# A change to a kernel

A Trainium2 kernel in raw Bass. Each change is traced through the code before it is run; then its result is given, and at the end why.

## The inputs

From the reference program:

~~~python
D_MODEL = 1024
BATCH = 1
SEQ = 512
DEPTH = 2
DEC_BATCH = 8
DEC_SEQ = 16
PAST_LEN = 256
CHUNK = 64
Q_BLOCK = 128
N_A = DEPTH // 2
N_B = DEPTH - N_A
SB_HEADS = 16
SB_HEAD_DIM = D_MODEL // SB_HEADS
SB_WIDTH = SB_HEADS * SB_HEAD_DIM
DA_HEADS = 8
DA_HEAD_DIM = D_MODEL // (2 * DA_HEADS)
DA_V_DIM = 2 * DA_HEAD_DIM
DA_WIDTH = DA_HEADS * DA_V_DIM
DA_QK_WIDTH = DA_HEADS * 2 * DA_HEAD_DIM
ROT_DIM = DA_HEAD_DIM // 4
ROPE_THETA = 500000.0
NORM_EPS = 1e-6
MASK_VALUE = -1e30
kernel_name = "yoco_stickbreak_diffattn_stream_step"
_drawn_inputs = setup_inputs
def setup_inputs(seed: int = 0) -> dict:
    key = jax.random.key(seed)
    ks = jax.random.split(key, 32)
    f32 = jnp.float32
    D = D_MODEL
    sd = D ** -0.5
    def nrm(k, shape, s=1.0):
        return jax.random.normal(k, shape, f32) * s
    def gain(k, shape):
        return 1.0 + 0.05 * jax.random.normal(k, shape, f32)
    return {
        "x_prompt": nrm(ks[0], (BATCH, SEQ, D)),
        "x_sample": nrm(ks[1], (DEC_BATCH, DEC_SEQ, D)),
        "c_prompt": nrm(ks[2], (BATCH, D)),
        "c_sample": nrm(ks[3], (DEC_BATCH, D)),
        "cache_a_k": nrm(ks[4], (N_A, DEC_BATCH, PAST_LEN, SB_HEADS, SB_HEAD_DIM)),
        "cache_a_v": nrm(ks[5], (N_A, DEC_BATCH, PAST_LEN, SB_HEADS, SB_HEAD_DIM)),
        "cache_b_k": nrm(ks[6], (DEC_BATCH, PAST_LEN, DA_HEADS, 2, DA_HEAD_DIM)),
        "cache_b_v": nrm(ks[7], (DEC_BATCH, PAST_LEN, DA_HEADS, DA_V_DIM)),
        "ln_pre_a": gain(ks[8], (N_A, D)),
        "ln_post_a": gain(ks[9], (N_A, D)),
        "mod_w_a": nrm(ks[10], (N_A, D, 3 * D), sd),
        "mod_b_a": nrm(ks[11], (N_A, 3 * D), 0.02),
        "w_in_a": nrm(ks[12], (N_A, D, 4 * SB_WIDTH), sd),
        "w_out_a": nrm(ks[13], (N_A, SB_WIDTH, D), SB_WIDTH ** -0.5),
        "ln_kv": gain(ks[14], (D,)),
        "mod_w_kv": nrm(ks[15], (D, 2 * D), sd),
        "mod_b_kv": nrm(ks[16], (2 * D,), 0.02),
        "w_kv_b": nrm(ks[17], (D, DA_QK_WIDTH + DA_WIDTH), sd),
        "ln_pre_b": gain(ks[18], (N_B, D)),
        "ln_post_b": gain(ks[19], (N_B, D)),
        "mod_w_b": nrm(ks[20], (N_B, D, 3 * D), sd),
        "mod_b_b": nrm(ks[21], (N_B, 3 * D), 0.02),
        "w_in_b": nrm(ks[22], (N_B, D, DA_QK_WIDTH + DA_WIDTH), sd),
        "w_out_b": nrm(ks[23], (N_B, DA_WIDTH, D), DA_WIDTH ** -0.5),
        "lambda_q1": nrm(ks[24], (N_B, DA_HEAD_DIM), 0.1),
        "lambda_k1": nrm(ks[25], (N_B, DA_HEAD_DIM), 0.1),
        "lambda_q2": nrm(ks[26], (N_B, DA_HEAD_DIM), 0.1),
        "lambda_k2": nrm(ks[27], (N_B, DA_HEAD_DIM), 0.1),
        "subln_b": gain(ks[28], (N_B, DA_V_DIM)),
    }
def setup_inputs(seed=0):
    import zlib
    import numpy as np
    out = dict(_drawn_inputs(seed))
    spreads = {}
    factors = {'mod_b_kv': 2.701, 'lambda_q1': 5.746, 'lambda_k1': 8.0}
    for name, (base, spread) in spreads.items():
        noise = np.random.default_rng([zlib.crc32(name.encode()), seed]).standard_normal(out[name].shape)
        drawn = base * np.exp(spread * noise) if base else spread * noise
        out[name] = __import__('jax').numpy.asarray(drawn.astype(out[name].dtype))
    for name, factor in factors.items():
        out[name] = (out[name] * factor).astype(out[name].dtype)
    return out
~~~

## The kernel

This version passes the check below. Parts that the changes do not touch are left out, as marked.

~~~python
import math
from contextlib import ExitStack
import numpy as np
import concourse.bass as bass
from concourse import mybir
from concourse.alu_op_type import AluOpType as ALU
F32 = mybir.dt.float32
BF16 = mybir.dt.bfloat16
F32R = mybir.dt.float32r
ACT = mybir.ActivationFunctionType
AX = mybir.AxisListType
P = 128
D = 1024
KT = D // P
SEQ = 512
NT = SEQ // P
NSEQ = 8
NEW = 16
TT = NT + 1
# ... lines 20 to 22 left out
KEYS = PAST + NEW
PAIRS = 8
HD = 64
NC = 512
ROWS = 1 + NSEQ
SCALE = HD ** -0.5
# ... lines 29 to 65 left out
def build(nc, i, o):
    ctx = ExitStack()
    with ctx:
        def sb(name, shape, dt=F32):
            return ctx.enter_context(nc.sbuf_tensor(name, shape, dt))
        def sem(name):
            return ctx.enter_context(nc.semaphore(name))
# ... lines 73 to 78 left out
        X, RA, RB, RC, RD, KN = (region(20) for _ in range(6))
        WR, RH = region(16), region(5)
# ... lines 81 to 95 left out
        G = [sb(f"gate_{l}", [P, 2, D]) for l in "ab"]
# ... lines 97 to 105 left out
        ss = sb("ss", [P, 2 * TT])
        rstd = sb("rstd", [P, 2 * TT])
        small = sb("small", [P, 64])
        ysq = sb("ysq", [P, 2, TT])
        yvar = sb("yvar", [P, 3, TT])
# ... lines 111 to 120 left out
        xh, h32a = tok(KN), feat(RB)
        kT, qT, gT, v, knat, qnat = feat(RA), feat(RB), feat(RC), tok(RD), tok(KN), tok(RC)
        xh2, hkv32, hb32 = tok(RC), feat(RD), feat(RB)
        kbT, qbT, vb, kbn, qbn, obuf = feat(RA), feat(RB), tok(RD), tok(KN), tok(X), tok(X)
        ysb = tok(KN)
        junk = [sub(RH, 2 * b, NC) for b in range(2)]
# ... lines 127 to 147 left out
        ps = [ctx.enter_context(nc.psum_tensor(f"bank{b}", [P, NC], F32)) for b in range(8)]
# ... lines 149 to 175 left out
        chunks = [("ak", wa, 2), ("ak", wa, 3), ("av", wa, 4), ("av", wa, 5), ("aq", wa, 0), ("aq", wa, 1),
# ... lines 177 to 179 left out
        SL = 4
        A0, YA, B0, YB = 0, 6, 8, 14
        dst_of = {"ak": knat, "av": v, "aq": qnat, "bk": kbn, "bv": vb, "bq": qbn}
        freed, count = {}, {"act": 0, "dve": 0}
        for ci, (kind, _, _) in enumerate(chunks):
# ... lines 185 to 205 left out
        s_const, s_mask, s_x, s_c, s_vec = sem("const_in"), sem("mask_in"), sem("x_in"), sem("c_in"), sem("vectors_in")
        s_maskb, s_silu_c, s_cz, s_lam, s_lamx = (sem(n) for n in (
            "masks_cast", "silu_c", "c_zeroed", "lambda_dots", "lambda_exp"))
        s_gb, s_first = sem("gate_vectors_in"), [sem(f"first_in{n}") for n in range(4)]
        s_w, s_mw = [sem(f"weights_in{b}") for b in range(2)], [sem(f"mod_weights_in{b}") for b in range(2)]
        s_whi, s_wlo, s_wu = sem("w_high"), sem("w_low"), sem("w_slot_used")
        s_mu, s_macc, s_msum, s_mout, s_mdone = (sem(n) for n in (
            "mod_slot_used", "mod_first_summed", "mod_partial_read", "mod_out", "mod_read"))
# ... lines 214 to 227 stand in the diff
        s_ghi, s_glo, s_g, s_gr = ([sem(f"g_{n}_{l}") for l in "ab"] for n in ("w_high", "w_low", "projected", "read"))
        a_z, a_sig, a_ex, a_mul, a_t, a_at, a_av, a_or = (sem("a_" + n) for n in (
            "z_ready", "sigmoids", "scanned", "a_ready", "t_ready", "at_ready", "o_ready", "o_read"))
        c_kt, c_krA, c_krV, c_q, c_z, c_sig, c_ex, c_mul, c_t, c_at, c_av, c_or, c_ot, c_od = (sem("c_" + n) for n in (
            "k_transposed", "k_read_act", "k_read_dve", "q_staged", "z_ready", "sigmoids", "scanned",
            "a_ready", "t_ready", "at_ready", "o_ready", "o_read", "o_transposed", "o_done"))
        c_k, c_v, c_vn = ([sem(f"c_{n}_in{b}") for b in range(2)] for n in ("k", "v", "vnew"))
        b_s, b_mx, b_nb, b_p, b_rc, b_c1, b_w, b_t, b_wt, b_o, b_or = (sem("b_" + n) for n in (
            "s_ready", "max", "neg_max", "p_ready", "reciprocal", "coefficient", "w_ready", "t_ready",
            "wt_ready", "o_ready", "o_read"))
        (d_kt, d_krA, d_krV, d_q, d_s, d_mx, d_nb, d_p, d_rc, d_rs, d_cm, d_wt, d_wtr, d_o, d_or) = (
            sem("d_" + n) for n in ("k_transposed", "k_read_act", "k_read_dve", "q_staged", "s_ready",
                                    "max", "neg_max", "p_ready", "reciprocal", "row_scale", "combiner", "wt_ready",
                                    "wt_read", "o_ready", "o_read"))
        d_k, d_v, d_vn, d_out = ([sem(f"d_{n}{b}") for b in range(2)] for n in ("k_in", "v_in", "vnew_in", "o_out"))
        s_osq, s_oss, s_ov, s_osr, s_og, s_oin, s_out = (sem(n) for n in (
            "o_squares", "o_sums", "o_var", "o_sqrt", "o_scaled", "o_sample_in", "y_stored"))
        def wait_slot_used(eng, n):
            ci, s = divmod(n, SL)
            if s == SL - 1:
                eng.wait_ge(s_pj, TT * (ci + 1))
            else:
                eng.wait_ge(s_wu, (SL - 1) * ci + s + 1)
        def wait_read(eng, ci, t):
            for e, v_ in freed[ci, t]:
                eng.wait_ge({"act": s_pjA, "dve": s_pjV}[e], v_)
        def wait_chunk_read(eng, ci):
            for t in (TT - 2, TT - 1):
# ... lines 256 to 265 stand in the diff
        for st, groups, banks in STAGES:
            tr_of[st] = []
            for g, grp in enumerate(groups):
                affine = st in ("xa", "xb")
                engines = ["dve"] if (affine and grp[0] == "s") or st == "og" else ["act", "dve"] if st == "xb" \
                    else [("act", "dve")[g % 2]]
                tr_of[st].append((len(uses), grp))
                uses.append((engines, banks[g % len(banks)]))
        def tr_done(n, e):
            return sum(e in u for u, _ in uses[:n + 1])
        def wait_tr_read(eng, n):
            for e in uses[n][0]:
                eng.wait_ge({"act": s_trA, "dve": s_trV}[e], tr_done(n, e))
        def wait_group_read(eng, st, grp):
            wait_tr_read(eng, next(n for n, g in tr_of[st] if g == grp))
        def wait_stage_read(eng, st):
            n = tr_of[st][-1][0]
            for e, s_ in (("act", s_trA), ("dve", s_trV)):
                if tr_done(n, e):
                    eng.wait_ge(s_, tr_done(n, e))
        def tr_dst(dst, grp):
            kind, k = grp
            return dst[:, k, 0:SEQ] if kind == "p" else dst[:, 4 * k:4 * k + 4, SEQ:TOK]
        def tr_bank(n, grp):
            b = ps[uses[n][1]]
            return b[:, :] if grp[0] == "p" else b[:, :].rearrange("p (a n) -> p a n", a=4)
# ... lines 292 to 298 stand in the diff
        for idx in range(len(ALL)):
            beside.setdefault((A0 + 2, idx + 1) if idx < 7 else (A0 + 3, idx - 6), []).append(("ka", idx))
            beside.setdefault((YB - 2, idx // 2), []).append(("kb", idx))
        for idx in range(len(HALVES[0])):
            beside.setdefault((YA - 1, idx + 1), []).append(("q1a", idx))
            beside.setdefault((YB - 1, idx + 3), []).append(("q1b", idx))
# ... lines 305 to 314 stand in the diff
                wait_slot_used(eng, SL * 11 + k // 2)
            else:
                wait_group_read(eng, "og", ("p", k))
        def h_columns(name):
            return slice(0, SEQ if name == "yb" else TOK)
# ... lines 320 to 326 stand in the diff
        block = ctx.enter_context(nc.Block())
        @block.sync
        def _(sp):
            sp.dma_start(cin, i["cT"]).then_inc(s_c, 16)
            sp.dma_start(const[:, :], i["consts"]).then_inc(s_const, 16)
            sp.dma_start(first[0], i["mod_w_a"][0].rearrange("(k p) n -> p k n", p=P)[:, :, 0:NC]).then_inc(s_first[0], 16)
# ... lines 333 to 408 left out
            sp.dma_start(x[:, 0:NT, :], i["x_prompt"].rearrange("b (t p) n -> p (b t) n", p=P)).then_inc(s_xr, 16)
            sp.dma_start(x[:, NT, :], i["x_sample"].rearrange("s q n -> (s q) n")).then_inc(s_xr, 16)
            for n in range(SL * YA + 2, SL * B0 + 2):
# ... lines 412 to 418 stand in the diff
            gates(1, SL * YB)
# ... lines 420 to 459 left out
            load(SL * YB + 2)
            load(SL * YB + 3)
            sp.wait_ge(s_tr, tr_of["og"][-1][0] + 1)
            sp.dma_start(x[:, :, :], x_scratch).then_inc(s_xr, 16)
            for n in range(SL * YB + 4, SL * len(chunks)):
# ... lines 465 to 471 stand in the diff
        @block.gpsimd
        def _(pool):
# ... lines 474 to 484 left out
            def stage_new(s, b, kt_src, q_src, kt_dst, q_dst, done, z_done):
# ... lines 486 to 489 left out
                for n, (dst, src) in enumerate(copies):
                    nc.gpsimd.tensor_copy(dst, src).then_inc(done, 1)
# ... lines 492 to 495 left out
            zero(qb)
# ... lines 497 to 509 stand in the diff
            pool.wait_ge(b_or, HEAD + NT * PAIRS)
            zero(qbb)
            zero(swT[:, :, P:WTW])
# ... lines 513 to 519 stand in the diff
                      *d_out, *s_ghi, *s_gr):
                act.sem_inc(s, HEAD)
            act.wait_ge(s_c, 16)
            act.wait_ge(s_cz, 1)
# ... lines 524 to 541 stand in the diff
                act.wait_ge(s_w[n % 2], 16 * (n // 2 + 1))
                if n >= 2:
                    wait_slot_used(act, n - 2)
                nc.scalar.activation(whl[:, n % 2, 0, :], wraw[n % 2], ACT.Copy).then_inc(s_whi, 1)
            def h_high(name, k):
                split_ready(act, name, k)
                n = h_columns(name)
                nc.scalar.activation(hhi[:, k, n], h_src[name][:, k, n], ACT.Copy).then_inc(s_hhi, 1)
# ... lines 550 to 575 stand in the diff
                n, grp = tr_of[stage][idx]
                if "act" in uses[n][0]:
                    act.wait_ge(s_tr, n + 1)
                    nc.scalar.activation(tr_dst(dst, grp), tr_bank(n, grp), ACT.Copy).then_inc(s_trA, 1)
            def stream(c0, c1, split=1, ahead=0):
                for n in range(SL * c0, SL * c1):
                    if SL * c0 + split <= n + 1 < SL * c1 + ahead:
                        w_high(n + 1)
                    for stage, idx in beside_slot(n):
                        read_group(stage, idx, tr_out[stage])
                    if n % SL == SL - 1:
                        read(n // SL)
                    if n // SL == 11:
                        for k in range(2 * (n % SL), 2 * (n % SL) + 2):
                            h_high("b", k)
            def affine(dst, k, bank, vs):
# ... lines 592 to 598 stand in the diff
                for idx, (n, (kind, k)) in enumerate(tr_of[stage]):
                    if stage == "xa" and idx in (0, 5):
                        act.wait_ge(s_mdone, 2 if idx == 0 else 4)
                    if "act" in uses[n][0]:
                        act.wait_ge(s_tr, n + 1)
                        affine(dst[:, k, 0:SEQ], k, tr_bank(n, (kind, k)), vs)
                    for k_ in split_behind(stage, idx):
                        h_high(name, k_)
                    if stage == "xa" and idx == 4:
                        w_high(2)
            modulate("xa", "xa", h32a, 0)
            stream(A0, YA, 3)
            act.wait_ge(s_stored["ak"], 32)
            def g_high(l, p, b):
                act.wait_ge(s_gw[l][b], (p - b) * 8 + 16)
                act.wait_ge(s_g[l], p * 2 + (HEAD - 2))
                nc.scalar.activation(whl[:, b, 0, :], wraw[b], ACT.Copy).then_inc(s_ghi[l], 1)
            def read_g(l, p, half):
                act.wait_ge(s_g[l], p * 2 + (HEAD + half + 1))
                nc.scalar.activation(gT[:, p, 320 * half:320 * (half + 1)], ps[7][:, 0:320], ACT.Copy).then_inc(s_gr[l], 1)
            wait_chunk_read(act, 5)
            act.wait_ge(s_mdone, len(tasks))
            def sig(p, u):
# ... lines 622 to 625 left out
                nc.scalar.activation(stay[:, u % 4, 0:w], ps[u % 4][:, 0:w], ACT.Sigmoid, scale=-SCALE).then_inc(a_sig, 1)
# ... lines 627 to 669 left out
            def sample_a(s, b, more, silus=()):
# ... lines 671 to 683 left out
                nc.scalar.activation(so[:, b], ps[6][:, 0:2 * P], ACT.Copy).then_inc(c_or, 1)
# ... lines 685 to 693 left out
            w_high(SL * YA)
            sample_a(NSEQ - 1, 1, False, silus=(0, 1))
            h_high("ya", 0)
            w_high(SL * YA + 1)
            for k in range(2, KT):
# ... lines 699 to 709 stand in the diff
            stream(B0, YB, 2)
            act.wait_ge(s_stored["bk"], 32)
            def exps(p, u):
                w = P * (NT - u)
                act.wait_ge(b_nb, p * NT + (HEAD + u + 1))
                act.wait_ge(b_t, p * NT + (HEAD + u - 1))
                for c in range(2):
                    nc.scalar.activation(pr[:, u % 2, c, 0:w], ps[2 * (u % 2) + c][:, 0:w], ACT.Exp,
                                         bias=small[:, 16 + 4 * u + c:17 + 4 * u + c], scale=SCALE,
                                         accum_out=small[:, 32 + 4 * u + c:33 + 4 * u + c]).then_inc(b_p, 1)
            def read_wt(p, u):
# ... lines 721 to 723 left out
                nc.scalar.activation(wT[:, u % 2, 0:w], ps[4 + u % 2][:, 0:w], ACT.Copy).then_inc(b_wt, 1)
            def read_o(p, u):
                act.wait_ge(b_o, p * NT + (HEAD + u + 1))
                nc.scalar.activation(obuf[:, NT - 1 - u, bass.ts(p, P)], ps[6][:, 0:P], ACT.Copy,
                                     scale=small[:, 34 + 4 * u:35 + 4 * u]).then_inc(b_or, 1)
# ... lines 729 to 752 left out
            def exps_s(s):
                for g in range(2):
                    act.wait_ge(d_nb, s * 2 + (HEAD + g + 1))
                    act.wait_ge(d_wt, s + HEAD)
                    nc.scalar.activation(spr[:, g, :], ps[2 + g][:, 0:KEYS], ACT.Exp, bias=small[:, 18 + g:19 + g],
                                         scale=SCALE, accum_out=small[:, 20 + g:21 + g]).then_inc(d_p, 1)
# ... lines 759 to 808 left out
            for j in range(2):
                wait_group_read(act, "og", ("s", j))
# ... lines 811 to 819 stand in the diff
            def link(ins):
                chain[0] += 1
                ins.then_inc(s_dve, 1)
                dve.wait_ge(s_dve, chain[0])
            for s in (a_ex, a_mul, a_or, c_ex, c_mul, c_od, c_krV, b_mx, b_nb, b_rc, b_c1, b_w, d_mx, d_nb, d_rc, d_rs,
# ... lines 825 to 840 stand in the diff
                if m < 4:
# ... lines 842 to 845 left out
            def finish_task(n):
                pos, r = tasks[n]
                group, _, c = mods[order[pos]]
                dve.wait_ge(s_mout, n + 1)
                if c < 4:
                    vi = {"a": 0, "kv": 2, "b": 4}[group] + c // 2
                    k = slice(4 * (c % 2), 4 * (c % 2) + 4)
                    dst = modT[:, vi, k, :]
# ... lines 854 to 862 left out
                else:
                    layer = 0 if group == "a" else 1
                    half = slice(NC * (c - 4), NC * (c - 3))
                    dve.wait_ge(s_gb, 64)
                    dst = G[layer][:, r, half]
                    link(nc.vector.tensor_tensor(dst, ps[7][:, :], gvec[layer][0][:, half], ALU.add))
                    nc.vector.tensor_tensor(dst, dst, gvec[layer][1][:, half], ALU.mult).then_inc(s_mdone, 1)
            def w_low(n):
                if n >= SL * len(chunks):
                    return
                dve.wait_ge(s_whi, n + 1)
                nc.vector.tensor_tensor(whl[:, n % 2, 1, :], wraw[n % 2], whl[:, n % 2, 0, :].bitcast(F32), ALU.subtract)\
                    .then_inc(s_wlo, 1)
            def h_low(name, k):
                dve.wait_ge(s_hhi, H_BASE[name] + k + 1)
                n = h_columns(name)
                nc.vector.tensor_tensor(hlo[:, k, n], h_src[name][:, k, n], hhi[:, k, n].bitcast(F32), ALU.subtract)\
                    .then_inc(s_hlo, 1)
# ... lines 881 to 915 stand in the diff
                    dve.wait_ge(s_tr, n + 1)
                    nc.vector.tensor_copy(tr_dst(dst, grp), tr_bank(n, grp)).then_inc(s_trV, 1)
            def stream(c0, c1, split=1, ahead=0):
                for n in range(SL * c0, SL * c1):
                    ci, s = divmod(n, SL)
                    if SL * c0 + split <= n + 1 < SL * c1 + ahead:
                        w_low(n + 1)
                    if n == SL * (YB - 1):
                        wait_chunk_read(dve, YB - 2)
                        rotate(qbn, gate0, 0, PAIRS)
                    for stage, idx in beside_slot(n):
                        read_group(stage, idx, tr_out[stage])
                    todo = tasks_of(ci - 1) if ci < YA else []
                    if s < len(todo):
                        finish_task(todo[s])
                    if s == SL - 1:
                        read(ci)
                        if ci < YA:
                            read_partial(4 + ci)
                    if ci == 11:
                        h_low("b", 2 * s)
                        h_low("b", 2 * s + 1)
                    if n == SL * 10 - 1:
                        wait_chunk_read(dve, 9)
                        rotate(kbn, gate0, 0, 2 * PAIRS)
            dve.wait_ge(s_vec, 64)
            link(nc.vector.tensor_tensor(lamv[:, 0:3:2, :], lamv[:, 0:3:2, :], lamv[:, 1:4:2, :], ALU.mult))
            nc.vector.tensor_reduce(small[:, 0:2], lamv[:, 0:3:2, :], AX.X, ALU.add).then_inc(s_lam, 1)
            dve.wait_ge(s_lamx, 1)
            link(nc.vector.tensor_tensor(small[:, 10:11], small[:, 3:4], small[:, 2:3], ALU.subtract))
            link(nc.vector.tensor_scalar(neglam[:, :], small[:, 10:11], -LAMBDA_INIT, None, ALU.add))
            dve.wait_ge(s_const, 16)
            link(nc.vector.scalar_tensor_tensor(sgn[:, :], const[:, C_M1:C_M1 + 1], neglam[:, 0:1],
                                                const[:, C_M0:C_M0 + 1], ALU.mult, ALU.add))
            link(nc.vector.tensor_scalar(subs[:, :], subs[:, :], 1.0 - LAMBDA_INIT, None, ALU.mult))
# ... lines 951 to 957 stand in the diff
            finish_task(1)
            def sample_affine(dst, n, j, vs):
                k = slice(4 * j, 4 * j + 4)
                d = dst[:, k, SEQ:TOK].rearrange("p k (s q) -> p k s q", s=NSEQ)
                src = ps[uses[n][1]][:, :].rearrange("p (k s q) -> p k s q", k=4, q=NEW)
                sc, sh = (modT[:, vs + a, k, 1:ROWS].unsqueeze(3).to_broadcast([P, 4, NSEQ, NEW]) for a in (1, 0))
                link(nc.vector.tensor_tensor(d, src, sc, ALU.mult))
                return nc.vector.tensor_tensor(d, d, sh, ALU.add)
# ... lines 966 to 968 left out
            for idx, (n, (kind, k)) in enumerate(tr_of["xa"]):
                if idx in (0, 5):
                    dve.wait_ge(s_mdone, 2 if idx == 0 else 4)
                if "dve" in uses[n][0]:
                    dve.wait_ge(s_tr, n + 1)
# ... lines 974 to 1008 left out
            def scan(p, u):
# ... lines 1010 to 1012 left out
                st = stay[:, u % 4, w - 1:0:-1]
# ... lines 1014 to 1053 left out
            def scans_s(s):
                for g in range(2):
                    dve.wait_ge(c_sig, s * 2 + (HEAD + g + 1))
                    dve.wait_ge(c_mul, s * 2 + (HEAD + g - 1))
                    st = sstay[:, g, KEYS - 1:0:-1]
# ... lines 1059 to 1088 left out
            for k in range(KT):
                dve.wait_ge(s_gact, k + 1)
                nc.vector.tensor_tensor(qT[:, k, :], qT[:, k, :], gT[:, k, :], ALU.mult).then_inc(s_gate, 1)
                if k >= 2:
                    h_low("ya", k - 1)
                if k == 0:
                    h_low("ya", 0)
# ... lines 1096 to 1116 stand in the diff
            rotate(qbn, gate0, PAIRS, 2 * PAIRS)
            dve.wait_ge(s_stored["bk"], 32)
            def maxes(p, u):
# ... lines 1120 to 1127 left out
                nc.vector.tensor_scalar(nb, mx, -SCALE, None, ALU.mult).then_inc(b_nb, 1)
# ... lines 1129 to 1225 left out
            h_low("yb", 4)
# ... lines 1227 to 1230 left out
                part = (slice(None), slice(4 * j, 4 * j + 4), slice(SEQ, TOK))
                nc.vector.tensor_tensor(hlo[part], gT[part], hhi[part].bitcast(F32), ALU.subtract).then_inc(s_hls, 1)
# ... lines 1233 to 1239 stand in the diff
                pe.sem_inc(s, HEAD)
# ... lines 1241 to 1281 left out
            def turn(stage, idx):
                src = tr_src[stage]
                n, (kind, k) = tr_of[stage][idx]
# ... lines 1285 to 1287 left out
                if stage == "og":
                    pe.wait_ge(s_og, NT if kind == "p" else TT)
# ... lines 1290 to 1297 stand in the diff
            natural_ready = {"ka": lambda: wait_chunk_read(pe, A0 + 1), "q1a": lambda: wait_chunk_read(pe, YA - 2),
                             "kb": lambda: pe.wait_ge(s_rot, 1), "q1b": lambda: pe.wait_ge(s_rot, 2)}
# ... lines 1300 to 1306 stand in the diff
                    steps = early + late + steps[TT * KT // 2:]
                for k, t in steps:
# ... lines 1309 to 1318 left out
                    if ci == A0:
                        if (k, t) == (1, 0):
                            wait_tr_read(pe, tr_of["xa"][3][0])
# ... lines 1322 to 1365 left out
            def gate(l, p, b, n):
# ... lines 1367 to 1452 left out
            def sample_a(s, b, more, first=False):
# ... lines 1454 to 1469 left out
                for g in range(2):
                    pe.wait_ge(c_at, s * 2 + (HEAD + g + 1))
                    for k in range(3):
                        w = P if k < 2 else NEW
                        for j in range(4):
                            pair = slice(P * (4 * g + j), P * (4 * g + j + 1))
                            v_ = vc[b][:, k, pair] if k < 2 else vnew[b][0:NEW, pair]
# ... lines 1477 to 1492 left out
            pe.wait_ge(c_krA, HEAD + 2 * NSEQ)
# ... lines 1494 to 1500 stand in the diff
            wait_chunk_read(pe, YB - 1)
# ... lines 1502 to 1545 left out
            def sample_b(s, b, more):
# ... lines 1547 to 1562 left out
                for g in range(2):
                    for k in range(3):
                        w = P if k < 2 else NEW
                        for j in range(4):
                            hh = 4 * g + j
                            v_ = vcb[b][:, k, g, P * j:P * (j + 1)] if k < 2 else vnewb[b][0:NEW, g, P * j:P * (j + 1)]
# ... lines 1569 to 1613 left out
~~~

## The check

Each version is built for the chip and then run in the instruction-level simulator with its race detector on. The run must end, and the outputs must be finite and agree with the reference within bounds. A version can fail by a data race, a semaphore race, a deadlock, NaN or inf, wrong values, a read of memory that it has not written, or a refusal by the build. The simulator fills memory that was never written with NaN and refuses most reads of bytes that still belong to an earlier tile.

## Change 1, to the kernel above

~~~diff
--- before.py
+++ after.py
@@ -214,14 +214,14 @@
         s_dve = sem("dve_chain")
         s_ss, s_var, s_sqrt, s_rstd, s_xh, s_xhA = (sem(n) for n in (
             "squares_summed", "variance", "sqrt_done", "rstd_ready", "normed_dve", "normed_act"))
-        NORM_DVE, NORM_ACT = (4, 0, 2), (1, 3)
+        NORM_DVE, NORM_ACT, NORM_DVE_B = (4, 0, 2), (1, 3), (0, 2, 4)
         s_tr, s_trA, s_trV = sem("transposed"), sem("transposed_read_act"), sem("transposed_read_dve")
         s_pj, s_pjA, s_pjV = sem("projected"), sem("projected_read_act"), sem("projected_read_dve")
         s_hhi, s_hlo, s_hhs, s_hls = sem("h_high"), sem("h_low"), sem("h_high_samples"), sem("h_low_samples")
         s_stored = {n: sem("stored_" + n) for n in ("ak", "av", "bk", "bv")}
         s_rot = sem("rotated")
-        s_yv, s_ysr, s_yr, s_ys, s_x2, s_x2p, s_xr, s_xs = (sem(n) for n in (
-            "y_variance", "y_sqrt", "y_rstd", "y_scaled", "x_updated_dve", "x_updated_pool", "x_back", "x_spilled"))
+        s_yv, s_ysr, s_yr, s_x2, s_xr, s_xs, s_skv = (sem(n) for n in (
+            "y_variance", "y_sqrt", "y_rstd", "x_updated", "x_back", "x_spilled", "samples_kv"))
         s_gact, s_gate = sem("gate_silu"), sem("gated")
         s_zero = sem("zeroed")
         s_gw = [[sem(f"g_weights_in{l}{b}") for b in range(2)] for l in "ab"]
@@ -256,10 +256,11 @@
                 wait_read(eng, ci, t)
         ALL = [("s", 0), ("s", 1)] + [("p", k) for k in range(KT)]
         MIXED = [("s", 0)] + [("p", k) for k in range(4)] + [("s", 1)] + [("p", k) for k in range(4, KT)]
+        MIXED_B = [("p", 0), ("s", 0), ("p", 1), ("p", 2), ("p", 3), ("s", 1)] + [("p", k) for k in range(4, KT)]
         HALVES = [[("s", j)] + [("p", 4 * j + k) for k in range(4)] for j in range(2)]
         STAGES = [("xa", MIXED, (6, 7, 6, 7, 6, 6, 7, 6, 7, 6)), ("ka", ALL, (6,)),
                   ("q1a", HALVES[0], (6,)), ("q2a", HALVES[1], (4, 5, 6)),
-                  ("xb", MIXED, (5, 6, 7)), ("kb", ALL, (5, 6, 7)),
+                  ("xb", MIXED_B, (5, 6, 7)), ("kb", ALL, (5, 6, 7)),
                   ("q1b", HALVES[0], (5, 6, 7)), ("q2b", HALVES[1], (4, 5, 6, 7)),
                   ("og", ALL[2:] + ALL[:2], (5, 6, 7))]
         tr_of, uses = {}, []
@@ -292,7 +293,7 @@
         beside = {}
         for k, idx in ((0, 4), (1, 5), (4, 7), (4, 8), (5, 9)):
             beside.setdefault((A0, k), []).append(("xa", idx))
-        for k, idx in ((0, 5), (0, 6), (1, 7), (2, 8), (2, 9)):
+        for k, idx in ((1, 4), (2, 5), (2, 6), (3, 7), (4, 8), (5, 9)):
             beside.setdefault((B0, k), []).append(("xb", idx))
         for k, idx in ((0, 4), (0, 5), (1, 6), (1, 7), (3, 8), (3, 9)):
             beside.setdefault((YB, k), []).append(("og", idx))
@@ -305,10 +306,13 @@
         H_BASE = {"xa": 0, "ya": KT, "kv": 2 * KT, "b": 3 * KT, "yb": 4 * KT}
         h_src = {"xa": h32a, "ya": feat(RB), "kv": hkv32, "b": hb32, "yb": gT}
         def split_ready(eng, name, k):
-            if name in ("xa", "kv"):
-                st = "xa" if name == "xa" else "xb"
-                wait_group_read(eng, st, ("p", k))
-                wait_group_read(eng, st, ("s", k // 4))
+            if name == "xa":
+                wait_group_read(eng, "xa", ("p", k))
+                wait_group_read(eng, "xa", ("s", k // 4))
+            elif name == "kv":
+                n = next(n for n, g in tr_of["xb"] if g == ("p", k))
+                eng.wait_ge(s_trA, tr_done(n, "act"))
+                eng.wait_ge(s_skv, k // 4 + 1)
             elif name == "ya":
                 eng.wait_ge(s_gate, k + 1)
             elif name == "b":
@@ -320,7 +324,7 @@
         def split_behind(stage, idx):
             if stage == "xa":
                 return {2: (0,), 3: (1,), 4: (2, 3), 6: (4,), 7: (5,), 8: (6,), 9: (7,)}.get(idx, ())
-            return {2: (0,), 3: (1,), 4: (2,), 5: (3,), 7: (4,), 8: (5,), 9: (6, 7)}.get(idx, ())
+            return {1: (0,), 2: (1,), 3: (2,), 4: (3,), 6: (4,), 7: (5,), 8: (6,), 9: (7,)}.get(idx, ())
         tr_out = {"ka": kT, "q1a": qT, "kb": kbT, "q1b": qbT}
         def beside_slot(n):
             return [g for k in (2 * (n % SL), 2 * (n % SL) + 1) for g in beside.get((n // SL, k), []) if g[0] in tr_out]
@@ -412,7 +416,6 @@
                 load(n)
             for t in range(TT):
                 sp.wait_ge(s_x2, t + 1)
-                sp.wait_ge(s_x2p, t + 1)
                 sp.dma_start(x_scratch[:, t, :], x[:, t, :]).then_inc(s_xs, 16)
             for n in range(SL * B0 + 2, SL * YB):
                 load(n)
@@ -465,7 +468,6 @@
                 load(n)
             for t in range(TT):
                 sp.wait_ge(s_x2, TT + t + 1)
-                sp.wait_ge(s_x2p, TT + t + 1)
                 sp.dma_start(out_p["y"][:, t, :] if t < NT else out_s["y"], x[:, t, :]).then_inc(s_out, 16)
             sp.wait_ge(s_out, 16 * TT)
             sp.wait_ge(s_stored["bk"], 32)
@@ -497,13 +499,6 @@
             with pool.Fori(0, NSEQ // 2) as it:
                 for b in range(2):
                     stage_new(it * 2 + b, b, kT, qT, ktc, qb, c_q, c_z)
-            def residual(layer):
-                pool.wait_ge(s_xr, 32 + 16 * layer)
-                for t in range(TT):
-                    pool.wait_ge(s_ys, layer * TT + t + 1)
-                    nc.gpsimd.tensor_tensor(x[:, t, 0:NC], x[:, t, 0:NC], ysb[:, t, 0:NC], ALU.add).then_inc(s_x2p, 1)
-                pool.wait_ge(s_x2p, (layer + 1) * TT)
-            residual(0)
             pool.wait_ge(s_rot, 1)
             store("bk", kbn, 9)
             store("bv", vb, 11)
@@ -513,7 +508,6 @@
             with pool.Fori(0, NSEQ // 2) as it:
                 for b in range(2):
                     stage_new(it * 2 + b, b, kbT, qbT, ktcb, qbb, d_q, d_s)
-            residual(1)
         @block.scalar
         def _(act):
             for s in (a_sig, a_at, c_sig, c_krA, c_at, c_or, b_p, b_wt, b_or, d_p, d_krA, d_wtr, d_or, s_osq,
@@ -524,18 +518,18 @@
             nc.scalar.activation(cT[:, :, 0:ROWS], cin, ACT.Silu).then_inc(s_silu_c, 1)
             act.wait_ge(s_lam, 1)
             nc.scalar.activation(small[:, 2:4], small[:, 0:2], ACT.Exp).then_inc(s_lamx, 1)
-            def square_sums(stage, dst, ready):
+            def square_sum(dst, n, t):
+                nc.scalar.activation(dst[:, t, :], x[:, t, :], ACT.Square, accum_out=ss[:, n:n + 1]).then_inc(s_ss, 1)
+            def normed(dst, n, t):
+                nc.scalar.activation(dst[:, t, :], x[:, t, :], ACT.Copy, scale=rstd[:, n:n + 1]).then_inc(s_xhA, 1)
+            def square_sums(dst):
                 for t in range(TT):
-                    ready(t)
-                    nc.scalar.activation(dst[:, t, :], x[:, t, :], ACT.Square,
-                                         accum_out=ss[:, TT * stage + t:TT * stage + t + 1]).then_inc(s_ss, 1)
-                act.wait_ge(s_var, stage + 1)
-                nc.scalar.activation(ss[:, TT * stage:TT * (stage + 1)], ss[:, TT * stage:TT * (stage + 1)],
-                                     ACT.Sqrt).then_inc(s_sqrt, 1)
-                act.wait_ge(s_rstd, stage + 1)
+                    square_sum(dst, t, t)
+                act.wait_ge(s_var, 1)
+                nc.scalar.activation(ss[:, 0:TT], ss[:, 0:TT], ACT.Sqrt).then_inc(s_sqrt, 1)
+                act.wait_ge(s_rstd, 1)
                 for t in NORM_ACT:
-                    nc.scalar.activation(dst[:, t, :], x[:, t, :], ACT.Copy, scale=rstd[:, TT * stage + t:TT * stage + t + 1])\
-                        .then_inc(s_xhA, 1)
+                    normed(dst, t, t)
             def w_high(n):
                 if n >= SL * len(chunks):
                     return
@@ -550,26 +544,46 @@
             def y_root(layer, t):
                 act.wait_ge(s_yv, layer * TT + t + 1)
                 nc.scalar.activation(yvar[:, 2, t:t + 1], yvar[:, 1, t:t + 1], ACT.Sqrt).then_inc(s_ysr, 1)
-            def y_scale(layer, t):
-                act.wait_ge(s_yr, layer * TT + t + 1)
-                act.wait_ge(s_pjV, freed[(YA, YB)[layer], t][1][1])
-                nc.scalar.activation(ysb[:, t, 0:NC], ysb[:, t, 0:NC], ACT.Copy, scale=yvar[:, 0, t:t + 1]).then_inc(s_ys, 1)
+            def y_square(ci, t):
+                act.wait_ge(s_pj, TT * ci + t + 1)
+                act.wait_ge(s_pjA, freed[ci, t][0][1] - 1)
+                nc.scalar.activation(junk[t % 2], ps[t][:, :], ACT.Square, scale=D ** -0.5,
+                                     accum_out=ysq[:, chunks[ci][2], t:t + 1]).then_inc(s_pjA, 1)
+            def y_end(layer):
+                def x_square(t):
+                    act.wait_ge(s_x2, t + 1)
+                    square_sum(xh2, TT + t, t)
+                def x_root(t):
+                    act.wait_ge(s_var, t + 2)
+                    nc.scalar.activation(ss[:, TT + t:TT + t + 1], ss[:, TT + t:TT + t + 1], ACT.Sqrt).then_inc(s_sqrt, 1)
+                def x_normed(t):
+                    if t in NORM_ACT:
+                        act.wait_ge(s_rstd, t + 2)
+                        normed(xh2, TT + t, t)
+                for t in range(TT):
+                    y_square((YA, YB)[layer] + 1, t)
+                    if layer == 0 and t:
+                        x_square(t - 1)
+                    y_root(layer, t)
+                    if layer == 0 and t:
+                        x_root(t - 1)
+                        x_normed(t - 1)
+                if layer == 0:
+                    w_high(SL * B0)
+                    x_square(NT)
+                    x_root(NT)
             def read(ci):
                 kind, c = chunks[ci][0], chunks[ci][2]
+                if kind[0] == "y":
+                    if c == 1:
+                        return y_end(int(ci >= YB))
+                    for t in range(TT):
+                        y_square(ci, t)
+                    return
                 for t in range(TT):
                     for e, v_ in freed[ci, t]:
-                        if e != "act":
-                            continue
-                        act.wait_ge(s_pj, TT * ci + t + 1)
-                        if kind[0] == "y":
-                            act.wait_ge(s_pjA, v_ - 1)
-                            nc.scalar.activation(junk[t % 2], ps[t][:, :], ACT.Square, scale=D ** -0.5,
-                                                 accum_out=ysq[:, c, t:t + 1]).then_inc(s_pjA, 1)
-                            if c == 1 and t:
-                                y_root(int(ci >= YB), t - 1)
-                                if t > 1:
-                                    y_scale(int(ci >= YB), t - 2)
-                        else:
+                        if e == "act":
+                            act.wait_ge(s_pj, TT * ci + t + 1)
                             nc.scalar.activation(dst_of[kind][:, t, NC * (c % 2):NC * (c % 2 + 1)], ps[t][:, :],
                                                  ACT.Copy).then_inc(s_pjA, 1)
             def read_group(stage, idx, dst):
@@ -592,7 +606,7 @@
                 nc.scalar.activation(dst, bank, ACT.Identity, bias=modT[:, vs, k, 0:1], scale=modT[:, vs + 1, k, 0:1])\
                     .then_inc(s_trA, 1)
             act.wait_ge(s_x, 32)
-            square_sums(0, xh, lambda t: None)
+            square_sums(xh)
             w_high(0)
             w_high(1)
             def modulate(stage, name, dst, vs):
@@ -699,11 +713,7 @@
                 silu(k)
                 h_high("ya", k - 1)
             h_high("ya", KT - 1)
-            stream(YA, B0, split=2, ahead=1)
-            y_root(0, NT)
-            y_scale(0, NT - 1)
-            y_scale(0, NT)
-            square_sums(1, xh2, lambda t: (act.wait_ge(s_x2, t + 1), act.wait_ge(s_x2p, t + 1)))
+            stream(YA, B0, split=2)
             w_high(SL * B0 + 1)
             modulate("xb", "kv", hkv32, 2)
             act.wait_ge(s_xs, 16 * TT)
@@ -811,9 +821,6 @@
                 part = (slice(None), slice(4 * j, 4 * j + 4), slice(SEQ, TOK))
                 nc.scalar.activation(hhi[part], gT[part], ACT.Copy).then_inc(s_hhs, 1)
             stream(YB, len(chunks), 2)
-            y_root(1, NT)
-            y_scale(1, NT - 1)
-            y_scale(1, NT)
         @block.vector
         def _(dve):
             chain = [0]
@@ -825,16 +832,15 @@
                       d_cm, d_krV, s_oss, *s_glo):
                 dve.sem_inc(s, HEAD)
             nc.vector.memset(cT[:, :, ROWS:32], 0.0).then_inc(s_cz, 1)
-            def norm(stage, dst):
-                a, b = TT * stage, TT * (stage + 1)
+            def variance(a, b, n):
                 dve.wait_ge(s_ss, b)
                 nc.vector.tensor_scalar(ss[:, a:b], ss[:, a:b], 1.0 / D, EPS, ALU.mult, ALU.add).then_inc(s_var, 1)
-                dve.wait_ge(s_sqrt, stage + 1)
+            def inverse_root(a, b, n):
+                dve.wait_ge(s_sqrt, n)
                 nc.vector.reciprocal(rstd[:, a:b], ss[:, a:b]).then_inc(s_rstd, 1)
-                dve.wait_ge(s_rstd, stage + 1)
-                for t in NORM_DVE:
-                    nc.vector.tensor_scalar(dst[:, t, :], x[:, t, :], rstd[:, a + t:a + t + 1], None, ALU.mult)\
-                        .then_inc(s_xh, 1)
+            def normed(dst, a, t, n):
+                dve.wait_ge(s_rstd, n)
+                nc.vector.tensor_scalar(dst[:, t, :], x[:, t, :], rstd[:, a:a + 1], None, ALU.mult).then_inc(s_xh, 1)
             def read_partial(m):
                 if m >= 2:
                     dve.wait_ge(s_mout, task_end[m - 2 if m < 6 else 2 * m - 7])
@@ -881,35 +887,49 @@
             def y_variance(layer, t):
                 nc.vector.tensor_scalar(yvar[:, 1, t:t + 1], ysq[:, 0, t:t + 1], ysq[:, 1, t:t + 1], EPS, ALU.add, ALU.add)\
                     .then_inc(s_yv, 1)
-            def residual(layer, t):
-                dve.wait_ge(s_ysr, layer * TT + t + 1)
-                nc.vector.reciprocal(yvar[:, 0, t:t + 1], yvar[:, 2, t:t + 1]).then_inc(s_yr, 1)
-                dve.wait_ge(s_yr, layer * TT + t + 1)
-                dve.wait_ge(s_xr, 32 + 16 * layer)
-                dve.wait_ge(s_pjV, freed[(YA, YB)[layer] + 1, t][1][1])
-                nc.vector.scalar_tensor_tensor(x[:, t, NC:D], ysb[:, t, NC:D], yvar[:, 0, t:t + 1], x[:, t, NC:D],
-                                               ALU.mult, ALU.add).then_inc(s_x2, 1)
+            def y_gated(ci, t):
+                c = chunks[ci][2]
+                dve.wait_ge(s_pjA, freed[ci, t][0][1])
+                if c == 1:
+                    y_variance(int(ci >= YB), t)
+                gate = G[int(ci >= YB)][:, int(t == NT), NC * c:NC * (c + 1)]
+                nc.vector.tensor_tensor(ysb[:, t, NC * c:NC * (c + 1)], ps[t][:, :], gate, ALU.mult).then_inc(s_pjV, 1)
+            def y_end(layer):
+                for t in range(TT):
+                    y_gated((YA, YB)[layer] + 1, t)
+                    if layer == 0 and t:
+                        variance(TT + t - 1, TT + t, t + 1)
+                    dve.wait_ge(s_ysr, layer * TT + t + 1)
+                    nc.vector.reciprocal(yvar[:, 0, t:t + 1], yvar[:, 2, t:t + 1]).then_inc(s_yr, 1)
+                    if layer == 0 and t:
+                        inverse_root(TT + t - 1, TT + t, t + 1)
+                    dve.wait_ge(s_yr, layer * TT + t + 1)
+                    dve.wait_ge(s_xr, 32 + 16 * layer)
+                    dve.wait_ge(s_pjV, freed[(YA, YB)[layer] + 1, t][1][1])
+                    nc.vector.scalar_tensor_tensor(x[:, t, :], ysb[:, t, :], yvar[:, 0, t:t + 1], x[:, t, :],
+                                                   ALU.mult, ALU.add).then_inc(s_x2, 1)
+                    if layer == 0 and t - 1 in NORM_DVE_B:
+                        dve.wait_ge(s_x2, t)
+                        normed(xh2, TT + t - 1, t - 1, t + 1)
+                if layer == 0:
+                    w_low(SL * B0)
+                    variance(TT + NT, 2 * TT, TT + 1)
+                    inverse_root(TT + NT, 2 * TT, TT + 1)
+                    normed(xh2, TT + NT, NT, TT + 1)
             def read(ci):
                 kind, c = chunks[ci][0], chunks[ci][2]
+                if kind[0] == "y":
+                    if c == 1:
+                        return y_end(int(ci >= YB))
+                    for t in range(TT):
+                        y_gated(ci, t)
+                    return
                 for t in range(TT):
                     for e, v_ in freed[ci, t]:
-                        if e != "dve":
-                            continue
-                        dve.wait_ge(s_pj, TT * ci + t + 1)
-                        if kind[0] == "y":
-                            dst = ysb[:, t, NC * c:NC * (c + 1)]
-                            dve.wait_ge(s_pjA, freed[ci, t][0][1])
-                        else:
-                            dst = dst_of[kind][:, t, NC * (c % 2):NC * (c % 2 + 1)]
-                        if kind[0] == "y" and c == 1:
-                            y_variance(int(ci >= YB), t)
-                        if kind[0] == "y":
-                            gate = G[int(ci >= YB)][:, int(t == NT), NC * c:NC * (c + 1)]
-                            nc.vector.tensor_tensor(dst, ps[t][:, :], gate, ALU.mult).then_inc(s_pjV, 1)
-                        else:
-                            nc.vector.tensor_copy(dst, ps[t][:, :]).then_inc(s_pjV, 1)
-                        if kind[0] == "y" and c == 1 and t:
-                            residual(int(ci >= YB), t - 1)
+                        if e == "dve":
+                            dve.wait_ge(s_pj, TT * ci + t + 1)
+                            nc.vector.tensor_copy(dst_of[kind][:, t, NC * (c % 2):NC * (c % 2 + 1)], ps[t][:, :])\
+                                .then_inc(s_pjV, 1)
             def read_group(stage, idx, dst):
                 n, grp = tr_of[stage][idx]
                 if "dve" in uses[n][0]:
@@ -951,7 +971,10 @@
             read_partial(0)
             finish_task(0)
             dve.wait_ge(s_x, 32)
-            norm(0, xh)
+            variance(0, TT, 1)
+            inverse_root(0, TT, 1)
+            for t in NORM_DVE:
+                normed(xh, t, t, 1)
             dve.wait_ge(s_mask, 16)
             nc.vector.tensor_copy(maskb[:, :], maskf).then_inc(s_maskb, 1)
             read_partial(1)
@@ -1096,21 +1119,36 @@
                 if k == 1:
                     w_low(SL * YA + 1)
             h_low("ya", KT - 1)
-            stream(YA, B0, split=2, ahead=1)
-            residual(0, NT)
-            norm(1, xh2)
-            for idx, (n, (kind, k)) in enumerate(tr_of["xb"]):
-                if idx == 5:
-                    w_low(SL * B0 + 1)
-                dve.wait_ge(s_tr, n + 1)
+            stream(YA, B0, split=2)
+            def both(idx):
+                n, (kind, k) = tr_of["xb"][idx]
                 if kind == "p":
                     dve.wait_ge(s_trA, tr_done(n, "act"))
                     prompt_affine(hb32, n, k, 4).then_inc(s_trV, 1)
                 else:
-                    sample_affine(hkv32, n, k, 2)
                     sample_affine(hb32, n, k, 4).then_inc(s_trV, 1)
-                for k_ in split_behind("xb", idx):
-                    h_low("kv", k_)
+            def samples_kv(idx):
+                n, (_, j) = tr_of["xb"][idx]
+                dve.wait_ge(s_tr, n + 1)
+                sample_affine(hkv32, n, j, 2).then_inc(s_skv, 1)
+            samples_kv(1)
+            both(0)
+            h_low("kv", 0)
+            dve.wait_ge(s_skv, 1)
+            both(1)
+            w_low(SL * B0 + 1)
+            both(2)
+            h_low("kv", 1)
+            both(3)
+            h_low("kv", 2)
+            both(4)
+            h_low("kv", 3)
+            samples_kv(5)
+            dve.wait_ge(s_skv, 2)
+            both(5)
+            for idx in range(6, 10):
+                both(idx)
+                h_low("kv", idx - 2)
             dve.wait_ge(s_xs, 16 * TT)
             stream(B0, YB, 2)
             wait_chunk_read(dve, YB - 1)
@@ -1233,7 +1271,6 @@
             for k in (5, 6, 7):
                 h_low("yb", k)
             stream(YB, len(chunks), 2)
-            residual(1, NT)
         @block.tensor
         def _(pe):
             for s in (a_z, a_t, a_av, c_kt, c_z, c_t, c_av, c_ot, b_s, b_t, b_o, d_kt, d_s, d_wt, d_o, *s_g):
@@ -1290,8 +1327,8 @@
                 for b in range(4):
                     t, f = (b, k) if kind == "p" else (NT, 4 * k + b)
                     if stage in ("xa", "xb"):
-                        ready, mine = (s_xh, NORM_DVE) if t in NORM_DVE else (s_xhA, NORM_ACT)
-                        pe.wait_ge(ready, len(mine) * int(stage == "xb") + mine.index(t) + 1)
+                        mine = NORM_ACT if t in NORM_ACT else NORM_DVE if stage == "xa" else NORM_DVE_B
+                        pe.wait_ge(s_xhA if t in NORM_ACT else s_xh, len(mine) * int(stage == "xb") + mine.index(t) + 1)
                     last = tp(ps[uses[n][1]][:, P * b:P * (b + 1)], src[:, t, P * f:P * (f + 1)], ident)
                 last.then_inc(s_tr, 1)
             tr_src = {"xa": xh, "ka": knat, "q1a": qnat, "q2a": qnat, "xb": xh2, "kb": kbn, "q1b": qbn, "q2b": qbn, "og": obuf}
@@ -1300,7 +1337,8 @@
             def project(ci, name):
                 steps = [(k, t) for k in range(KT) for t in range(TT)]
                 if ci >= YA:
-                    steps[-2 * TT:] = [(k, t) for t in range(TT) for k in (KT - 2, KT - 1)]
+                    last_k = 4 if ci in (YA + 1, YB + 1) else 2
+                    steps[-last_k * TT:] = [(k, t) for t in range(TT) for k in range(KT - last_k, KT)]
                 if ci == YB:
                     late = [(k, NT) for k in range(KT // 2)]
                     early = [(k, t) for k in range(KT // 2) for t in range(NT)]
@@ -1494,7 +1532,7 @@
             pe.wait_ge(c_krV, HEAD + 2 * NSEQ)
             for ci in range(YA, B0):
                 project(ci, "ya")
-            for idx in range(5):
+            for idx in range(4):
                 turn("xb", idx)
             for ci in range(B0, YB):
                 project(ci, "kv" if ci < B0 + 4 else "b")
~~~

### Trace

1. Hunks in order.
 - Names: adds NORM_DVE_B = (0, 2, 4) and `s_skv`; drops `s_ys` and `s_x2p`.
 - MIXED_B puts ("p",0) before ("s",0) in stage "xb", banks (5,6,7).
 - `beside` for B0: turns idx 4..9 at k = 1,2,2,3,4,5; formerly idx 5..9 at k = 0,0,1,2,2.
 - `split_ready` for "kv" uses `s_trA` and `s_skv`; `split_behind` for "xb" is renumbered.
 - SP drops the `s_x2p` waits; Pool drops `residual`.
 - ACT: `square_sum`, `normed`, `y_square`, `y_end`; `stream(YA, B0, split=2)` loses `ahead=1`, and `w_high(SL * B0)` moves into `y_end`.
 - DVE: `variance`, `inverse_root`, `normed`, `y_gated`, `y_end`; the xb loop is unrolled with `both` and `samples_kv`.
 - PE: ready counts use NORM_DVE_B; `last_k` is 4 in chunks YA+1 and YB+1; four xb turns instead of five precede B0.

2. Layer 0 `y_end`, ACT against DVE. At t=0 ACT runs `y_square(7,0)` and `y_root(0,0)`; DVE runs `y_gated`, waits s_ysr 1, and updates x[:,0,:] to s_x2=1. At t=1 ACT squares x tile 0 after s_x2>=1, giving s_ss=6. DVE `variance(5,6,2)` waits s_ss 6 and gives s_var=2; ACT `x_root(0)` waits s_var 2 and gives s_sqrt=2; DVE `inverse_root` waits s_sqrt 2. At t=4 the numbers are s_x2>=4, s_ss 9, s_var 5, s_sqrt 5, s_rstd 5, and ACT normalises tile 3. At the tail: s_x2>=5, s_ss 10, s_var 6, s_sqrt 6, s_rstd 6. In each pair ACT's `x_square` precedes its `y_root`, and DVE's `variance` precedes its wait on s_ysr, so no cycle forms here.

3. Does dropping `dve.wait_ge(s_pj, ...)` in `y_gated` leave the bank read unordered? ACT's `y_square` waits s_pj `TT * ci + t + 1` and its completion raises s_pjA, which DVE awaits through `freed[ci, t][0][1]`. The order from the PE write to the DVE read follows, and the ACT and DVE reads of one bank stay apart, as the Trainium skill's PSUM page requires of two engines on one bank and quadrant.

4. x and xh2. The full-width `scalar_tensor_tensor` waits s_yr, s_xr and s_pjV, so both halves of ysb are complete. It has two SBUF tensor inputs over all 128 partitions and a [P,1] scalar, which VectorE takes. ACT writes square junk into xh2[:, t] and DVE's `normed` overwrites it only after s_rstd, which follows s_ss. xh2 is RC; gT lies there too, and its last layer-a reader is the DVE gating, earlier in DVE's program and awaited through `s_gate`. Tiles placed by left-out lines cannot be seen.

5. Residual columns 0:512 were Pool's. Pool's `s_x2p` incrementer is removed along with both SP waits and ACT's lambda that named it, so no wait on it remains in the printed lines. SP's s_x2 t+1 now covers the whole tile.

6. PE ready counts for xb: DVE normalises tiles 0 (t=1), 2 (t=3) and 4 (tail), matching NORM_DVE_B; ACT normalises 1 and 3. `mine.index(t)` agrees with the increment order, so this one closes.

7. `last_k = 4` in chunk 7: the last 20 steps run k=4..7 for each t. Slots 30 and 31 sit in whl[0] and whl[1] together; n=31 needs slot 29 used, which is k=2,3, already past. Slot 30 is freed at (5,4), and `w_high(32)` waits for it only after ACT's t loop. Nothing PE needs in chunk 7 depends on that.

8. xb ordering on DVE: `both` runs idx 0..9 in order, so s_trV counts match `tr_done`. `samples_kv(1)` precedes `both(0)`: idx 0, 1 and 2 use banks 5, 6 and 7, turned before any reuse. `h_high("kv", 0)` on ACT follows idx 1 with s_trA after p0 and s_skv 1, both reachable. `h_high("kv", 4)` follows idx 6 and needs s_skv 2, from `samples_kv(5)`, which DVE reaches after `both(4)`.

9. Is each h tile reachable from the new turn places? PE turns idx 0..3 first; k=1 gives idx 4 (p3), k=2 gives s1 and p4, k=3 p5, k=4 p6, k=5 p7. Tile k=3 needs idx 4, k=4 needs idx 5 and 6, k=5 needs idx 7, k=6 idx 8, k=7 idx 9. Every tile is turned before its k.

10. The weights of chunk B0=8 are slots n=32 (k=0,1), 33 (k=2,3), 34 (k=4,5) and 35 (k=6,7); `beside_slot` maps k=2(n%SL), 2(n%SL)+1 to slot n. Who makes slot 34? ACT: `w_high(SL * B0)` is in `y_end`, then `w_high(SL * B0 + 1)`, then `modulate("xb", "kv", hkv32, 2)`, then `act.wait_ge(s_xs, 16 * TT)`, then `stream(B0, YB, 2)`. In `stream` the condition `SL * c0 + split <= n + 1` is 34 <= n+1, so `w_high(34)` is issued at n=33, after all of `modulate`. Inside `modulate` the only other call is `if stage == "xa" and idx == 4: w_high(2)`, which does not fire for "xb".

11. When does `modulate("xb")` end? Its idx 9 is ("p",7) with "act" in its engines, so ACT waits `act.wait_ge(s_tr, n + 1)` for that turn. The new list places idx 9 at (B0, 5). PE gets to k=5 only past k=4, because for chunk 8 only k=6,7 are reordered (`last_k` = 2). The k=4 matmuls read slot 34 from whl. So PE at k=4 waits for `w_high(34)` and `w_low(34)`, ACT reaches `w_high(34)` only after idx 9, and idx 9 is turned by PE only at k=5.

12. Does DVE offer a way out? Its `w_low(SL * B0 + 1)` follows `both(1)`, but `w_low(34)` is in `stream(B0, YB, 2)` after `both(9)`. `both(9)` waits s_trA for idx 9, and `w_low(34)` itself waits s_whi 35. DVE sits on the same cycle.

13. Could the turn at (B0,5) run before k=4? The loop of `project` that issues the turns and waits for the weights is left out. Stage "xa" has the same shape: idx 9 at (A0,5), and there `w_high(2)` sits at idx 4 with `stream(A0, YA, 3)`. That placement fits turns at k=4,5 sitting behind slot 2's weights. The old xb list ended at k=2, within slots 32 and 33, so `split` 2 sufficed there. SP's loads do not break the cycle, since loading wraw does not split it.

14. Forecast: the arithmetic chain of `y_end`, the PSUM reads and the h counts close. The certain fault is the cycle in chunk B0: PE at k=4 needs s_whi 35, ACT is held on s_tr for xb idx 9, and that turn lies at k=5 on PE. It depends on no timing and is met on every schedule, so the run is expected to hang. The one reservation is the unseen body of `project`.

Verdict before the run: it deadlocks (chance of passing: 5 in 100).

### Result

The version deadlocked.

~~~text
DeadlockException: Deadlock detected!
simulate(): machine quiescent with 10 timeline(s) still parked — deadlock:
  Core 0: DVE waits for ACT, ACT waits for PE, PE waits for DVE.
  The program has branches, so an instruction said to be still to come may never run.
  Core 0: DVE is stuck at I-3374 (TensorScalarPtr, kernel.py:990): transposed_read_act (Sem135) is 21 and must be >= 22. ACT I-1671 (Activation, kernel.py:606) would add 1, but ACT is stuck at it; 12 more instructions would add to it.
  Core 0: ACT is stuck at I-1671 (Activation, kernel.py:606): transposed (Sem134) is 38 and must be >= 39. PE I-7372 (Matmult, kernel.py:1332) would add 1, but comes 4 instructions after I-7365, where PE is stuck; 31 more instructions would add to it.
  Core 0: PE is stuck at I-7365 (EventSemaphore, just before kernel.py:1332): w_low (Sem120) is 34 and must be >= 35. DVE I-3383 (TensorTensor, kernel.py:880) would add 1, but comes 5 instructions after I-3374, where DVE is stuck; 29 more instructions would add to it.
  Core 0: PL is stuck at I-712 (EventSemaphore, just before kernel.py:485): rotated (Sem148) is 0 and must be >= 1. DVE I-3414 (TensorTensor, kernel.py:1023) would add 1, but come
~~~

## Trying a fix

Steps 10 to 12 found it: PE lacks `w_low` 35, slot 34's split, ACT lacks `transposed` 39, DVE lacks `transposed_read_act` 22. The turn is idx 8 at (B0, 4), one before idx 9. Splitting slot 34 inside the xb loops keeps the new places.

~~~diff
--- before.py
+++ after.py
@@ -621,4 +621,6 @@
                     if stage == "xa" and idx == 4:
                         w_high(2)
+                    if stage == "xb" and idx == 6:
+                        w_high(SL * B0 + 2)
             modulate("xa", "xa", h32a, 0)
             stream(A0, YA, 3)
@@ -718,5 +720,5 @@
             modulate("xb", "kv", hkv32, 2)
             act.wait_ge(s_xs, 16 * TT)
-            stream(B0, YB, 2)
+            stream(B0, YB, 3)
             act.wait_ge(s_stored["bk"], 32)
             def exps(p, u):
@@ -1150,6 +1152,8 @@
                 both(idx)
                 h_low("kv", idx - 2)
+                if idx == 6:
+                    w_low(SL * B0 + 2)
             dve.wait_ge(s_xs, 16 * TT)
-            stream(B0, YB, 2)
+            stream(B0, YB, 3)
             wait_chunk_read(dve, YB - 1)
             rotate(qbn, gate0, PAIRS, 2 * PAIRS)
~~~

Idx 6 is turned at k=2, after slot 32's last matmul at k=1, so `w_high(34)` and `w_low(34)` complete without the turns at k=4 and 5. With `split` 3 both streams resume at slot 35, which k=6 needs, so no slot is split twice. SP loads slot 34 after the spills, which wait only on `s_x2`. The remaining risk is a race or a second fault in the unseen bodies or in the later layer. Chance of passing: 82 in 100.

The patched version passed the check.

The run confirms that the early split of slot 34 ends the deadlock, and no second fault shows; a chip did not run it. It cures: `w_low(SL * B0 + 2)` no longer waits for the turns at k=4 and 5. All of the turn places stay. ACT and DVE now split that slot before reading idx 7. That PE finishes slot 32 before it turns idx 6 is inferred from the order of the steps, since part of `project` is left out.

## Why change 1 failed

The rule comes from the code: a wait never ends when every increment it still lacks lies behind a wait of the same cycle. These are the program's own semaphores and queues, so a chip would hang too (not run).

Before the change the xb list ended at k=2, in slot 33, so `modulate` could finish before PE needed slot 34. That order protected `stream(B0, YB, 2)`, which splits slot 34 only after all ten groups.

The trace in hindsight. The forecast was right. Steps 10 to 12 decided it: slot 34 is split only after `modulate`, while late turns sit behind its weights.

Step 14 is false in "ACT is held on s_tr for xb idx 9, and that turn lies at k=5": ACT is parked one group earlier, at idx 8, turned at k=4. DVE likewise parks in `both(8)`, before the `both(9)` that step 12 names.

The result settles step 13's doubt, which rested on the left-out body of `project`: the weights wait for k=4 precedes the turn placed there. The numbers of steps 2 and 6 recount correctly. The trace named no second fault, and the patched version showed none.

To carry over. When work is moved later in one engine's queue, check what that engine awaits before the work's new place, and that no other engine issues this only after it has waited for the moved work. Here the split of a weight slot has to be issued before the first read that waits for a turn behind that slot, or the turn has to stay ahead of the slot.
